# A change to a kernel

A Trainium2 kernel in Tile. Each change is traced through the code before it is run; then its result is given, and at the end why.

## The inputs

From the reference program:

~~~python
D_MODEL = 1024
BATCH = 1
SEQ = 2048
DEPTH = 1
CHUNK = 64
N_META = 16
D_MIX = D_MODEL
HEAD_DIM = 64
LRU_WIDTH = D_MIX // 4
LRU_HEADS = LRU_WIDTH // HEAD_DIM
CONV_A = 4
LRU_C = 8.0
FOX_WIDTH = D_MIX // 2
FOX_HEADS = FOX_WIDTH // HEAD_DIM
Q_BLOCK = 128
RWKV_WIDTH = D_MIX - LRU_WIDTH - FOX_WIDTH
RWKV_HEADS = RWKV_WIDTH // HEAD_DIM
W_RANK = 64
A_RANK = 64
G_RANK = 128
V_RANK = 32
GN_EPS = 64e-5
A_COLS = 2 * LRU_WIDTH
B_COLS = 3 * FOX_WIDTH + FOX_HEADS
C_COLS = 3 * RWKV_WIDTH + W_RANK + A_RANK + G_RANK
D_IN = A_COLS + B_COLS + C_COLS
C_SPLITS = (RWKV_WIDTH, 2 * RWKV_WIDTH, 3 * RWKV_WIDTH, 3 * RWKV_WIDTH + W_RANK, 3 * RWKV_WIDTH + W_RANK + A_RANK)
D_FF = 2816
CONV_F = 3
EPS = 1e-6
kernel_name = "hybrid_lru_fox_rwkv7_stream_block"
~~~

The reference program's inputs, by name, type and shape:

~~~text
x: float32 [1, 2048, 1024]
meta_tokens: float32 [16, 1024]
norm_mix_pre: float32 [1, 1024]
norm_mix_post: float32 [1, 1024]
norm_ffn_pre: float32 [1, 1024]
norm_ffn_post: float32 [1, 1024]
w_in: float32 [1, 1024, 3080]
w_out: float32 [1, 1024, 1024]
lru_conv_w: float32 [1, 4, 256]
lru_conv_b: float32 [1, 256]
lru_gate_a_w: float32 [1, 4, 64, 64]
lru_gate_a_b: float32 [1, 256]
lru_gate_x_w: float32 [1, 4, 64, 64]
lru_gate_x_b: float32 [1, 256]
lru_lambda: float32 [1, 256]
fox_f_bias: float32 [1, 8]
rwkv_mu: float32 [1, 1024]
rwkv_w0: float32 [1, 256]
rwkv_w_up: float32 [1, 64, 256]
rwkv_a0: float32 [1, 256]
rwkv_a_up: float32 [1, 64, 256]
rwkv_g_up: float32 [1, 128, 256]
rwkv_v0: float32 [0, 256]
rwkv_v_down: float32 [0, 256, 32]
rwkv_v_up: float32 [0, 32, 256]
rwkv_k_k: float32 [1, 256]
rwkv_k_a: float32 [1, 256]
rwkv_r_k: float32 [1, 4, 64]
rwkv_ln_w: float32 [1, 256]
rwkv_ln_b: float32 [1, 256]
ffn_up: float32 [1, 1024, 5632]
ffn_conv: float32 [1, 3, 5632]
ffn_down: float32 [1, 2816, 1024]
~~~

## The kernel

This version passes the check below. Parts that the changes do not touch are left out, as marked.

~~~python
from contextlib import ExitStack, nullcontext
import concourse.bass as bass
import concourse.tile as tile
from concourse import mybir
from concourse.masks import make_identity
from concourse._compat import with_exitstack
F32 = mybir.dt.float32
F32R = mybir.dt.float32r
BF16 = mybir.dt.bfloat16
I32 = mybir.dt.int32
AF = mybir.ActivationFunctionType
ALU = mybir.AluOpType
# ... lines 13 to 15 left out
P = 128
D = 1024
KD = D // P
META = 16
SEQ = 2048
# ... lines 21 to 27 left out
class Core:
    def __init__(self, tc, ctx):
        self.tc = tc
        self.nc = tc.nc
        self.ctx = ctx
        self.uid = 0
        nc = self.nc
        self.const = ctx.enter_context(tc.tile_pool(name="const", bufs=1))
        self.ident = self.const.tile([P, P], F32, name="ident")
# ... lines 37 to 43 stand in the diff
        return f"{s}_{self.uid}"
    def evac(self, out, src):
        self.flip ^= 1
        if self.flip:
            self.acted = self.nc.scalar.activation(out, src, AF.Copy)
        else:
            self.nc.vector.tensor_copy(out, src)
    def row_bcast(self, vec, name):
        n = vec.shape[0]
        t = self.const.tile([P, n], F32, name=name)
        self.nc.sync.dma_start(t[:], vec.rearrange("(o n) -> o n", o=1).broadcast_to([P, n]))
        return t
RSQRT_SEED = float(0x5F3759DF)
def rsqrt(nc, y, x, t, each=None):
    stt = nc.vector.scalar_tensor_tensor
    nc.vector.tensor_scalar(y.bitcast(I32), x.bitcast(I32), -0.5, RSQRT_SEED, op0=ALU.mult, op1=ALU.add)
    for i in range(3):
        stt(t, y, -0.5, y, op0=ALU.mult, op1=ALU.mult)
        nc.vector.tensor_tensor(t, t, x, op=ALU.mult)
        if each is not None and i == 2:
# ... lines 64 to 88 left out
def rstd_of(core, v, src, width, junk):
    ss = v[:, 4:5]
    if core.root:
        half = width // 2
        sums = ss, v[:, 5:6]
        for i, acc in enumerate(sums):
            cs = slice(half * i, half * i + half)
            core.nc.scalar.activation(junk[:, cs], src[:, cs], AF.Square, accum_out=acc)
        return rstd_root(core, v, sums, width)
    core.nc.scalar.activation(junk, src, AF.Square, accum_out=ss)
    if core.power is not None:
        ms, y = v[:, 0:1], v[:, 2:3]
        core.nc.vector.tensor_scalar(ms, ss, 1.0 / width, EPS, op0=ALU.mult, op1=ALU.add)
# ... lines 102 to 111 stand in the diff
        rs = rstd_of(core, v[:rows], xt[:rows], D, junk[:rows])
    nc.vector.scalar_tensor_tensor(xt[:rows], xt[:rows], rs, gain[:rows], op0=ALU.mult, op1=ALU.mult)
    transpose_split(core, psum, xt, rows, pieces)
def transpose_split(core, psum, xt, rows, pieces):
    nc = core.nc
    for k0 in range(0, KD, 4):
        ps = psum.tile([P, 4, P], F32, tag="mm", name=core.n("pst"))
        for k in range(4):
            nc.tensor.transpose(
                ps[:, k, :rows], xt[:rows, (k0 + k) * P : (k0 + k + 1) * P], core.ident[:rows, :rows]
            )
# ... lines 123 to 130 stand in the diff
    load_parts(core, raws, src, hi[:], lo[:])
    return hi, lo
def load_parts(core, raws, src, hi, lo, behind=()):
    pool, tag, bufs = raws
    raw = pool.tile(list(hi.shape), F32, tag=tag, name=core.n("raw"), bufs=bufs)
    core.loaded = core.nc.sync.dma_start(raw[:], src)
    with ExitStack() as order:
        for ins in behind:
            order.enter_context(core.tc.issue_after(ins.ins))
        core.rounded = core.nc.scalar.activation(hi, raw[:], AF.Copy)
    core.nc.vector.tensor_tensor(lo, raw[:], hi, op=ALU.subtract)
# ... lines 142 to 145 left out
def w_in_tokens(part):
    tiles = [(0, META)] + [(META + P * i, P) for i in range(SEQ // P)]
    cuts = ((0, 4, 7), (7, 10, 13), (13, 15, 17))[part]
    return [tiles[a:e] for a, e in zip(cuts, cuts[1:])]
def w_in_norm(core, pools, psum, x, meta, gain, part):
    blocks = []
    for b, tl in enumerate(w_in_tokens(part)):
        t0 = tl[0][0]
        n = sum(r for _, r in tl)
        hi = pools["xn"].tile([P, KD, n], F32R, tag=f"xh{b}", name=core.n("xh"))
        lo = pools["xn"].tile([P, KD, n], F32R, tag=f"xl{b}", name=core.n("xl"))
        blocks.append((t0, n, tl, hi, lo))
    def tile(block, s, rows):
        t0, _, _, hi, lo = block
        src = meta if s < META else x[s - META : s - META + rows, :]
        late = part == 1 and (s, rows) not in blocks[0][2][:2]
        after = (lambda: core.tc.issue_after(core.rounded.ins)) if late else nullcontext
        norm_transpose(core, pools, psum, src, rows, gain, [(hi, lo, s - t0, 0, rows)], after)
    core.unturned = []
    for block in blocks:
        for s, rows in block[2]:
            if block is blocks[1]:
                core.unturned.append((block, s, rows))
            else:
                tile(block, s, rows)
    core.turn_tile = lambda: tile(*core.unturned.pop(0))
# ... lines 172 to 184 stand in the diff
        core.turns += part == 2
        pl, tags = (pools["nt"], ("nt_x", "nt_x")) if core.turns % 4 > 1 else (pools["w"], ("wh", "wl"))
        pair = [pl.tile([P, KD, P], F32R, tag=tag, name=core.n(s)) for s, tag in zip(("wh", "wl"), tags)]
    for t, kept in zip(pair, w_in_kept(scr, c0)):
        t = t[:].rearrange("p k c -> p (k c)").bitcast(F32)
        core.loaded = core.nc.sync.dma_start(*((kept, t) if part == 0 else (t, kept)))
    return pair
def w_in_step(core, pools, psum, weights, block, kind, c0, scr):
    nc = core.nc
    wh, wl = weights
    st = pools["st"]
    t0, n, tl, hi, lo = block
    ps = psum.tile([P, 512], F32, tag="mm", name=core.n("psp"))
    for k in range(KD):
        mm3(nc, ps[:, :n], wh[:, k], wl[:, k], hi[:, k], lo[:, k], k == 0, k == KD - 1)
    if kind in ("q", "k"):
        sc = 0.125 if kind == "q" else 1.0
        r0 = c0 - (512 if kind == "q" else 1024)
        oh = st.tile([P, 400], F32R, tag="sth", name=core.n("sth"))
        ol = st.tile([P, 400], F32R, tag="stl", name=core.n("stl"))
        core.acted = nc.scalar.activation(oh[:, :n], ps[:, :n], AF.Copy, scale=sc)
        nc.vector.scalar_tensor_tensor(ol[:, :n], ps[:, :n], sc, oh[:, :n], op0=ALU.mult, op1=ALU.subtract)
        nc.sync.dma_start(scr[kind + "h"][r0 : r0 + P, t0 : t0 + n], oh[:, :n].bitcast(F32))
        nc.sync.dma_start(scr[kind + "l"][r0 : r0 + P, t0 : t0 + n], ol[:, :n].bitcast(F32))
# ... lines 209 to 211 left out
    if kind != "v":
        r0 = c0 if kind == "a" else c0 - 2056 + A_ROWS
# ... lines 214 to 218 left out
        for i, (s, rows) in enumerate(tl):
# ... lines 220 to 234 left out
def w_in_gate(core, pools, psum, w_in, blocks, scr, part):
    nc = core.nc
    c0 = 2048
    home, tag = (("us", "us"), ("nt", "nt_x"), ("w", "wh"))[part]
    w = pools[home].tile([P, KD, P], F32R, tag=tag, name=core.n("fw"))
    flat, kept = w[:].rearrange("p k c -> p (k c)").bitcast(F32), w_in_kept(scr, 3 * D)[0]
    if part == 0:
        raw = pools["st"].tile([P, KD, 8], F32, tag="stv", name=core.n("fraw"))
        nc.sync.dma_start(raw[:], w_in[:, c0 : c0 + 8].rearrange("(k p) c -> p k c", p=P))
        nc.vector.memset(w[:].bitcast(F32), 0.0)
        nc.scalar.activation(w[:, :, 0:8], raw[:], AF.Copy)
        nc.vector.tensor_tensor(w[:, :, 32:40], raw[:], w[:, :, 0:8], op=ALU.subtract)
# ... lines 247 to 249 left out
    def products(t0, n, tl, hi, lo):
        ps = psum.tile([P, 512], F32, tag="mm", name=core.n("psf"))
        for k in range(KD):
            nc.tensor.matmul(ps[:, :n], w[:, k], hi[:, k], start=k == 0, stop=False)
            nc.tensor.matmul(ps[:, :n], w[:, k], lo[:, k], start=False, stop=k == KD - 1)
        a = pools["st"].tile([8, 400], F32, tag="sth", name=core.n("fa"))
        nc.scalar.activation(a[:, :n], ps[32:40, :n], AF.Copy)
# ... lines 257 to 260 left out
def w_in_part(core, pools, psum, w_in, blocks, scr, part):
    gate = w_in_gate(core, pools, psum, w_in, blocks, scr, part)
    units = [("c", 2056 + P * i) for i in range(8)] + [("a", P * i) for i in range(4)]
    units += [(s, c + P * i) for s, c in (("k", 1024), ("v", 1536), ("q", 512)) for i in range(4)]
    waiting = [None]
    def step(*args):
        after = w_in_step(core, pools, psum, *args, scr)
        if waiting[0]:
            waiting[0]()
        waiting[0] = after
# ... lines 271 to 277 stand in the diff
        gate(*block)
        yield i > 0
        for w, kind, c0 in firsts:
            step(w, block, kind, c0)
            if core.unturned:
                core.turn_tile()
            yield i > 0
        while core.unturned:
            core.turn_tile()
    del units[: len(firsts)]
    for kind, c0 in units[:-2]:
        w = w_in_weights(core, pools, w_in, c0, scr, part)
        for block in blocks:
            step(w, block, kind, c0)
            yield block is blocks[-1]
    last = [(w_in_weights(core, pools, w_in, c0, scr, part), kind, c0) for kind, c0 in units[-2:]]
    for block in blocks:
        for w, kind, c0 in last:
            step(w, block, kind, c0)
            yield kind == "q" and c0 == last[-1][2]
def scratch(tc, ctx, core):
    dr = ctx.enter_context(tc.tile_pool(name="scr", bufs=1, space=DRAM))
    scr = {
# ... lines 301 to 307 left out
        "mix": dr.tile([D, T], F32, name="scr_mix"),
        "h": dr.tile([T, D], F32, name="scr_h"),
        "ff": dr.tile([FF, SEQ], F32, name="scr_ff"),
        "part": dr.tile([SEQ, D], F32, name="scr_part"),
        "us": dr.tile([NFF, P, 4 * 512], F32, name="scr_us"),
        "wo": dr.tile([KD, 2, P, D], F32, name="scr_wo"),
        "wk": dr.tile([3 * D // P + 1, 2, P, D], F32, name="scr_wk"),
# ... lines 315 to 317 left out
        scr[s] = dr.tile([512, T], F32, name="scr_" + s)
# ... lines 319 to 327 left out
    core.future = c.tile([META, META], F32, name="future")
    core.futureb, core.identb = (c.tile([P, P], BF16, name=s) for s in ("futureb", "identb"))
# ... lines 330 to 335 left out
    core.ones_row = c.tile([1, P], F32, name="ones_row")
    nc.vector.memset(core.ones_row[:], 1.0)
    core.ccol = c.tile([P, NKT, NH], F32, name="ccol")
    nc.vector.memset(core.ccol[:], 0.0)
    core.cref = c.tile([P, NKT, NH], F32, name="cref")
    core.ncref = c.tile([1, NKT, NH], F32, name="ncref")
    core.ctail = c.tile([NH, META], F32, name="ctail")
    nc.vector.memset(core.ctail[:], 0.0)
    core.ones_col = c.tile([P, 1], F32R, name="ones_col")
    nc.vector.memset(core.ones_col[:].bitcast(F32), 1.0)
    core.ones_64 = c.tile([META, 64], F32, name="ones_64")
    nc.vector.memset(core.ones_64[:], 1.0)
    core.ones_8 = c.tile([NH, 1], F32, name="ones_8")
    nc.vector.memset(core.ones_8[:], 1.0)
def gate_block(core, R, f_bias, scr, tl):
    nc = core.nc
    t0, n = tl[0][0], sum(r for _, r in tl)
    if t0 == 0:
        core.fb = core.const.tile([NH, 1], F32, name="fb")
        nc.sync.dma_start(core.fb[:], f_bias.rearrange("(h o) -> h o", o=1))
# ... lines 356 to 362 stand in the diff
    nc.scalar.activation(a, a, AF.Ln, bias=1.0)
    nc.vector.tensor_scalar(x, x, core.fb[:], 0.0, op0=ALU.add, op1=ALU.min)
    nc.vector.tensor_tensor(x, x, a, op=ALU.subtract)
    o = META if t0 else 0
    call = R.t([NH, 512], "sq")[:, : o + n]
    c = call[:, o:]
    if o:
        nc.vector.tensor_copy(call[:, :o], core.ctail[:])
    nc.vector.tensor_tensor_scan(
# ... lines 372 to 375 left out
    nc.scalar.activation(ch, c, AF.Copy, scale=-1.0)
    nc.vector.scalar_tensor_tensor(cl, c, -1.0, ch, op0=ALU.mult, op1=ALU.subtract)
# ... lines 378 to 380 left out
    ps = R.pe()
# ... lines 382 to 386 left out
        ps = R.pe()
# ... lines 388 to 390 left out
    ps = R.pe()
# ... lines 392 to 396 left out
    nc.scalar.activation(core.ncref[:, js].rearrange("p j h -> p (j h)"), ps[0:1, :w], AF.Copy, scale=-1.0)
class Attn:
    ONES = 1
    def __init__(self, core, pool, psum, more, scr):
        self.core, self.pool, self.psum, self.more, self.scr = core, pool, psum, more, scr
# ... lines 402 to 426 left out
    def fixed(self, q, k, ones):
        if q is not None:
# ... lines 429 to 431 left out
        if k is not None:
# ... lines 433 to 452 left out
    def keys(self, h, nt):
        nc, scr = self.nc, self.scr
        n = META + P * (nt - 1)
# ... lines 456 to 472 left out
        def values():
            nc.sync.dma_start(v1[:, : nt - 1], scr["v"][: n - META, r].rearrange("(j p) d -> p j d", p=P))
            nc.sync.dma_start(v1[:META, nt - 1], scr["v"][n - META : n, r])
# ... lines 476 to 478 left out
        nc, core, scr = self.nc, self.core, self.scr
        k1, k2, v1 = keys
        r = slice(64 * h, 64 * h + 64)
        t0, n, ref = META + 512 * b, 512, 4 * b
# ... lines 483 to 494 left out
        for i, (qo, rows, prior) in enumerate(qt):
# ... lines 496 to 513 left out
        ps = self.mx()
# ... lines 515 to 527 left out
    def meta(self, pool):
        nc, core, scr = self.nc, self.core, self.scr
# ... lines 530 to 537 left out
        for t, r0, src in ((k2, 0, "kh"), (q3, 0, "qh"), (k1, 0, "kh"), (k1, 64, "kl"), (q1, 0, "qh"), (q1, 64, "qh"), (q2, 0, "ql")):
            nc.sync.dma_start(t[r0 : r0 + 64].bitcast(F32), heads(src))
# ... lines 540 to 545 left out
        ps = eight(self.mx(), META)
# ... lines 547 to 556 left out
        nc.vector.scalar_tensor_tensor(sh[:, 0], sh[:, 0], -1.0, ref, op0=ALU.mult, op1=ALU.subtract)
        tt(sh[:, 1], ref, col, op=ALU.subtract)
        yield
        ps = self.mx()
# ... lines 561 to 563 left out
        ps = eight(self.mx(), META)
# ... lines 565 to 589 left out
    def weights(self, h, b, keys, queries, fill):
        nc, core, scr = self.nc, self.core, self.scr
        k1, k2, v1 = keys
        q1, q2, bias = queries
        t0, n = META + 512 * b, 512
# ... lines 595 to 602 left out
        def group_scores(group):
            nonlocal done
            out = []
            for jj in range(0, len(group), 2):
# ... lines 607 to 610 left out
                for j, rows, c0, mw, mo in group[jj : jj + 2]:
                    w, ks = n - c0, P * j
                    ps = self.ps("sc", 2)
                    nc.tensor.matmul(ps[:rows, :w], k1[:, ks : ks + rows], q1[:, c0:n], start=True, stop=False)
                    self.scored = nc.tensor.matmul(
                        ps[:rows, :w], k2[:, ks : ks + rows], q2[:, c0:n], start=False, stop=True
# ... lines 617 to 626 left out
        def group_values(group, ps_, start, end):
# ... lines 628 to 631 left out
            for i, ((p, _), (j, rows, c0, mw, mo)) in enumerate(zip(ps_, group)):
                at = 64 * (i % 2)
                with core.tc.issue_after(self.scored.ins):
# ... lines 635 to 639 left out
                if i % 2 == 0 and i + 1 < len(group):
                    core.tc.add_manual_dep(
                        mm.ins, ps_[i + 1][1].ins.name,
# ... lines 643 to 658 left out
        def ending(po, acc):
            while len(self.later) > 8:
                self.later.pop(0)[2]()
            o, oh = self.t([64, 512], "o", bufs=4), self.t([64, 512], "oh")
            c1 = kt[1][2]
            nc.scalar.activation(oh[:, c1:n], po[64:128, c1:n], AF.Copy)
            if c1:
                nc.scalar.activation(o[:, :c1], po[0:64, :c1], AF.Copy)
# ... lines 667 to 672 left out
            def single():
                ps = self.mx()
                nc.tensor.matmul(ps[0:1, :n], core.ones_col[:].bitcast(F32), acc[:, :n], start=True, stop=True)
                core.acted = nc.scalar.activation(acc[0:1, :n], ps[0:1, :n], AF.Copy)
                queue.dma_start(scr["den"][h : h + 1, ts], acc[0:1, :n])
                queue.dma_start(dcol[:, :g], scr["den"][h, ts].rearrange("(p c) -> p c", c=g))
            def total():
                ah, al = (self.t([P, 512], "oh", F32R) for _ in range(2))
                core.acted = nc.scalar.activation(ah[:, :n], acc[:, :n], AF.Copy)
                nc.gpsimd.tensor_tensor(al[:, :n], acc[:, :n], ah[:, :n], op=ALU.subtract)
# ... lines 683 to 685 left out
                nc.scalar.activation(acc[0:1, :n], ps[0:1, :n], AF.Copy)
                queue.dma_start(scr["den"][h : h + 1, ts], acc[0:1, :n])
                queue.dma_start(dcol[:, :g], scr["den"][h, ts].rearrange("(p c) -> p c", c=g))
            def invert():
# ... lines 690 to 692 left out
                queue.dma_start(rb[0][:, :n], scr["rden"][h : h + 1, ts].broadcast_to([64, n]))
# ... lines 694 to 697 left out
            for d, f in zip(self.DELAYS, (single if queue is nc.gpsimd else total, invert, scale)):
# ... lines 699 to 711 left out
    def flush(self):
# ... lines 713 to 715 left out
        while self.loads:
            self.loads.pop(0)()
# ... lines 718 to 722 left out
    def tick(self):
        self.clock += 1
        while self.later and self.later[0][0] <= self.clock:
            with self.core.tc.issue_after(self.reduced.ins):
                self.later.pop(0)[2]()
        if self.clock % 2:
            with self.core.tc.issue_after(self.reduced.ins):
                next(self.beside, None)
    AHEAD = 2
    def run(self, pool, third):
        self.queue = self.nc.sync
        ready = []
        for half, bs in enumerate(((0, 1), (2, 3))):
            if half:
                self.rear(third, "k2_2")
                self.beside = self.meta(pool)
            for h in range(NH):
                self.wide = (half, h) >= WIDE
                keys = self.keys(h, 4 * bs[-1] + 5)
                for b in bs:
# ... lines 743 to 746 left out
                    if len(ready) == self.AHEAD:
                        self.weights(*ready.pop(0), fill)
# ... lines 749 to 763 left out
        while len(self.later) > 1:
            self.later.pop(0)[2]()
def columns(core, pool, psum, vecs, name, out=None):
    nc = core.nc
    total = sum(v.shape[0] for v in vecs)
    if out is None:
        out = core.const.tile([P, total], F32, name=name)
    at = 0
    rows = pool.tile([P, P], F32, tag="colrows", name=core.n("rows"))
    todo = list(vecs)
    done = 0
    while todo:
        v = todo.pop(0)
# ... lines 777 to 864 left out
class Rwkv:
# ... lines 866 to 871 left out
        self.core, self.pool, self.dpool, self.psum, self.epsum = core, pool, dpool, psum, epsum
        self.scr, self.k = scr, k
# ... lines 874 to 882 left out
        raw = self.t([P, 2, 260], "raw", bufs=2)[:, :, : c1 - c0]
# ... lines 884 to 887 left out
        raw = self.raw(C0R + row, c0 - 1, c0 + n)
# ... lines 889 to 897 left out
        c0 = PAD + self.start(b)
        nc, k, core = self.nc, self.k, self.core
# ... lines 900 to 916 left out
        for rows, s, out in ((slice(0, 64), "w0_h", sig), (slice(64, 128), "a0_h", av)):
# ... lines 918 to 927 left out
        rows = min(P, n)
        spans = [(q, p) for q in range(n // rows) for p in range(2)]
        ps = self.pe()
# ... lines 931 to 946 left out
        ps = both(self.pe())
# ... lines 948 to 977 left out
        ps = self.pe()[:, : 2 * n]
# ... lines 979 to 982 left out
    def chunks(self, b, nch, sg, rav, bk, wc, bon):
        nc, k, core = self.nc, self.k, self.core
# ... lines 985 to 990 left out
        for c0 in range(0, m2, 4):
# ... lines 992 to 1056 left out
        xt, xr, u1, x1 = (xu[:, i] for i in range(4))
# ... lines 1058 to 1079 left out
        ps = bank(32)
# ... lines 1081 to 1083 left out
        tt(u1, ps, m1.to_broadcast([P, m2, 32]), op=ALU.mult)
        yield
        ps = bank(32)
# ... lines 1087 to 1091 left out
        ps = bank(32)
# ... lines 1093 to 1099 left out
        ps = bank(32)
# ... lines 1101 to 1106 left out
        ps = bank(32)
# ... lines 1108 to 1113 left out
        ps = bank(64)
# ... lines 1115 to 1155 left out
        gain = self.ps().rearrange("p (c a t) -> p c a t", a=2, t=64)
# ... lines 1157 to 1183 left out
        mean, ss, r1, t0 = (sm[:R_, i] for i in range(4))
# ... lines 1185 to 1234 left out
        t0 = self.start(b) + a
# ... lines 1236 to 1281 left out
    t0 = max(0, Rwkv.start(b))
    n = min(T, Rwkv.start(b + 1)) - t0
    c0 = PAD + t0
# ... lines 1285 to 1299 left out
        ps = R.pe()
# ... lines 1301 to 1331 left out
        self.core, self.pools, self.wide, self.turn = core, pools, False, -1
# ... lines 1333 to 1340 left out
def w_out_split(core, pool, w_out, scr):
    for k in range(KD):
        raw = pool.tile([P, D], F32, tag="nt_x", name=core.n("raw"))
        with core.tc.issue_after(core.loaded.ins):
            core.nc.sync.dma_start(raw[:], w_out[k * P : (k + 1) * P, :])
        yield
        hi, lo = (pool.tile([P, D], F32R, tag="nt_x", name=core.n("wo")) for _ in range(2))
        with core.tc.issue_after(core.acted.ins):
            core.nc.scalar.activation(hi[:], raw[:], AF.Copy)
        core.nc.vector.tensor_tensor(lo[:], raw[:], hi[:], op=ALU.subtract)
        with core.tc.issue_after(core.loaded.ins):
            for i, t in enumerate((hi, lo)):
                core.nc.sync.dma_start(scr["wo"][k, i], t[:].bitcast(F32))
        yield
def w_out_load(core, pool, scr):
    nc = core.nc
    wh = pool.tile([P, KD, D], F32R, tag="woh", name="woh", bufs=1)
    wl = pool.tile([P, KD, D], F32R, tag="wol", name="wol", bufs=1)
# ... lines 1359 to 1362 left out
def w_out_tile(core, pool, psum, scr, w, x, meta, gain, s, rows, v, after=(), behind=()):
# ... lines 1364 to 1368 left out
    with ExitStack() as order:
        for ins in after:
            order.enter_context(core.tc.issue_after(ins.ins))
        load_parts(core, (pool, "wr", 1), mixed, mh[:, :, :rows], ml[:, :, :rows], behind)
    xt = pool.tile([P, D], F32, tag="wx", name=core.n("wx"))
    nc.sync.dma_start(xt[:rows], meta[s : s + rows, :] if s < META else x[s - META : s - META + rows, :])
    halves = []
    for c in range(2):
        ps = psum.next()
# ... lines 1378 to 1381 left out
    junk = pool.tile([P, D], BF16, tag="jk", name=core.n("jk"), bufs=1)
    add_normed(core, pool, halves, rows, gain, xt, [junk[:, 512 * c : 512 * c + 512] for c in range(2)])
    nc.sync.dma_start(scr["h"][s : s + rows, :], xt[:rows])
    return rstd_of(core, v[:rows], xt[:rows], D, junk[:rows]) if v is not None else None
def add_normed(core, pool, halves, rows, gain, x, junk):
# ... lines 1387 to 1391 left out
    if core.root:
        r1 = rstd_root(core, v[:rows], (s0, s1), D)
    else:
        nc.vector.tensor_tensor(s0, s0, s1, op=ALU.add)
        r1 = rstd_from(nc, v[:rows], s0, D, core.apart)
    for c in range(2):
        cs = slice(512 * c, 512 * c + 512)
        y = halves[c][:rows]
        nc.vector.scalar_tensor_tensor(y, y, r1, gain[:rows, cs], op0=ALU.mult, op1=ALU.mult)
        core.finished = nc.vector.tensor_tensor(x[:rows, cs], x[:rows, cs], y, op=ALU.add)
def add_scaled(core, pool, halves, gain, x, junk):
# ... lines 1403 to 1407 left out
    for c, y in enumerate(halves):
        nc.vector.tensor_tensor(y, y, gain[:, 512 * c : 512 * c + 512], op=ALU.mult)
    r1 = rstd_root(core, v, sums, D)
# ... lines 1411 to 1418 left out
HK = KD // 2
# ... lines 1420 to 1425 left out
def ffn_fetch(core, pool, scr, s, rows):
    xt = pool.tile([P, D], F32, tag="nt_x", name=core.n("xt"))
    t0 = s + META - HALO
    core.nc.sync.dma_start(xt[:rows], scr["h"][t0 : t0 + rows, :])
    return xt
def ffn_norm(core, psum, xt, s, rows, rs, gain, quarters, sup, after=nullcontext):
    nc = core.nc
    with after():
        nc.vector.scalar_tensor_tensor(xt[:rows], xt[:rows], rs[:rows], gain[:rows], op0=ALU.mult, op1=ALU.mult)
    for half in range(2):
        ps = psum.tile([P, 4, P], F32, tag="mm", name=core.n("pst"))
        for k in range(HK):
            k0 = P * (HK * half + k)
            nc.tensor.transpose(ps[:, k, :rows], xt[:rows, k0 : k0 + P], core.ident[:rows, :rows])
# ... lines 1440 to 1453 left out
def ffn_sums(core, q, after=nullcontext):
    q["t3"] = q["b0"]
    for k in range(HK):
        for o, x, y in (("t1", "b0", "a0"), ("t2", "b1", "t1"), ("t3", "b1", "b0"), ("t4", "a1", "t2")):
            with after():
                core.nc.gpsimd.tensor_tensor(q[o][:, k], q[x][:, k], q[y][:, k], op=ALU.subtract)
            yield
def split(core, hi, lo, src, eng=None):
    core.nc.scalar.activation(hi, src, AF.Copy)
    (eng or core.nc.vector).tensor_tensor(lo, src, hi, op=ALU.subtract)
def ffn_operand(core, pools, q, i):
    core.slot = (getattr(core, "slot", -1) + 1) % len(pools)
# ... lines 1466 to 1469 left out
def up_sums(core, pool, w_up, scr, js):
# ... lines 1471 to 1473 left out
    for j, z in ((j, n * i) for j in js for i in range(2)):
# ... lines 1475 to 1480 left out
        for o, x, y in ((v0, g0, v0), (g0, v1, g0), (g1, g1, g0)):
            tt(o, x, y, op=ALU.subtract)
# ... lines 1483 to 1485 left out
def down_sums(core, raws, w_down, scr, after):
    nc = core.nc
    for k in range(DOWN_PAIRS):
        l0, r0, l1, r1 = q = [raws.tile([P, 512], F32, tag="uq", name=core.n("ds")) for _ in range(4)]
# ... lines 1490 to 1492 left out
        for i, (o, x, y) in enumerate(((l0, r0, l0), (r0, r1, r0), (r1, r1, l0), (l1, l1, r1))):
            with after():
                nc.gpsimd.tensor_tensor(o[:], x[:], y[:], op=ALU.subtract)
# ... lines 1496 to 1498 left out
SUM_OF = {"s1": ("v0", "v1", ALU.add), "s2": ("s1", "g0", ALU.subtract), "s4": ("g1", "s2", ALU.subtract),
          "s3": ("g0", "v0", ALU.subtract)}
class UpWeights:
    def __init__(self, core, raws, ring, w_up, scr, j, sup):
        self.core, self.raws, self.ring, self.w_up, self.scr, self.j = core, raws, ring, w_up, scr, j
        self.own = sup == 0 and j not in EARLY
        self.raw = {s: self.load(s) for s in ("g0", "v0", "v1", "g1")} if self.own else {}
    def new(self):
        return self.raws.tile([P, HK, P], F32, tag="uq", name=self.core.n("uq"))
    def load(self, s):
        raw, j = self.new(), self.j
        if s in SUMS:
            src = self.kept(s)
        else:
            r0, c0 = 512 * int(s[1]), FF * (s[0] == "v") + P * j
            src = self.w_up[r0 : r0 + 512, c0 : c0 + P].rearrange("(k p) c -> p k c", p=P)
        self.core.nc.sync.dma_start(raw[:], src)
# ... lines 1516 to 1519 left out
    def operand(self, i):
        core, s = self.core, OPERANDS[i][0]
# ... lines 1522 to 1530 left out
        self.ring.append(self.ring.pop(0))
# ... lines 1532 to 1547 left out
def ffn_up(core, raws, ring, pool, banks, w_up, cw, scr, between, tokens):
# ... lines 1549 to 1552 left out
    ahead = UpWeights(core, raws, ring, w_up, scr, 0, 0)
# ... lines 1554 to 1558 left out
    def conv(src, u, j, n):
        y = pool.tile([P, FBLK], F32, tag="uy", name=core.n("uy"), bufs=UY)
        cc = u * NFF + j
        core.taken = nc.scalar.activation(y[:, :n], src[:, 2 : n + 2], AF.Copy, scale=cw[:, 88 + cc : 89 + cc])
        for i in (1, 0):
            core.conved = stt(
                y[:, :n], src[:, i : n + i], cw[:, 44 * i + cc : 44 * i + cc + 1], y[:, :n], op0=ALU.mult, op1=ALU.add
# ... lines 1566 to 1570 left out
        core.pooled = nc.gpsimd.tensor_tensor(v[:, :n], g[:, :n], v[:, :n], op=ALU.mult)
        nc.sync.dma_start(scr["ff"][P * j : P * j + P, b0 : b0 + n], v[:, :n])
    for at, (sup, j) in enumerate(units):
# ... lines 1574 to 1578 left out
        if more:
            ahead = UpWeights(core, raws, ring, w_up, scr, *units[at + 1][::-1])
        ws_next, bank = [], {}
        turn ^= 1
        for i, (name, (_, _, at_)) in enumerate(PRODUCTS.items()):
# ... lines 1584 to 1590 left out
            behind = nullcontext()
            if name in ("p1", "p5", "p6"):
                t = s({"p1": "ga", "p5": "vb", "p6": "u2"}[name])
                copied = nc.scalar.activation(t, ps, AF.Copy)
                ga, vb, u2 = (t, None, None) if name == "p1" else (ga, t, None) if name == "p5" else (ga, vb, t)
                if at == 0:
                    behind = core.tc.issue_after(copied.ins)
            with behind:
# ... lines 1599 to 1620 left out
            else:
                src = ps
                if not more:
                    src = s("ga")
                    nc.scalar.activation(src, ps, AF.Copy)
                va = conv(src, 1, j, n[0])
# ... lines 1627 to 1637 left out
def down_operands(core, raw, slot, w_down, scr, k, some=range(len(DOWN_PRODUCTS))):
    out, of = [], list(DOWN_PRODUCTS.values())
    for i in some:
        s, t = of[i][1], raw()
        if s in DOWN_SUMS:
            a = 512 * DOWN_SUMS.index(s)
            src = scr["ds"][k, :, a : a + 512]
        else:
            r0, c0 = P * (2 * k + int(s[1])), 512 * (s[0] == "r")
            src = w_down[r0 : r0 + P, c0 : c0 + 512]
        core.nc.sync.dma_start(t, src)
# ... lines 1649 to 1652 left out
class Down:
    def __init__(self, core, spool, fpool, rpool, epool, psum, scr, gain, out):
        self.core, self.spool, self.fpool, self.rpool, self.epool, self.psum = core, spool, fpool, rpool, epool, psum
        self.scr, self.gain, self.out = scr, gain, out
    def side(self, k, pair):
        core, nc = self.core, self.core.nc
        u = self.fpool.tile([P, 8, P], F32, tag="u", name=core.n("u"))
        src = self.scr["ff"][2 * P * k : 2 * P * (k + 1), 2 * P * pair : 2 * P * (pair + 1)]
        self.loaded = nc.sync.dma_start(
            u[:, 0:4].rearrange("p (j i) t -> p j (i t)", j=2), src.rearrange("(j p) t -> p j t", p=P)
# ... lines 1663 to 1670 left out
        tt(s2, s1, a0, op=ALU.subtract)
        tt(s3, a0, b0, op=ALU.subtract)
        tt(s4, a1, s2, op=ALU.subtract)
# ... lines 1674 to 1678 left out
    def pair(self, pair, ks, weights, ahead, rest=None, stored=False, following=None):
        core, nc = self.core, self.core.nc
        tt = nc.vector.tensor_tensor
        ps = {s: self.bank() for s in DOWN_PRODUCTS}
        if rest:
            ps["rb"] = self.bank()
        def products(k, side, some):
            for (name, (s, _)), wk in list(zip(DOWN_PRODUCTS.items(), weights(k)))[some]:
                last = k == ks[-1] and not (rest and name in ("p2", "p3", "p4"))
                mm3(nc, ps[name][:], *side[s], wk[:, 0], wk[:, 1], k == ks[0], last, stored)
        kept = []
        for i, k in enumerate(ks):
# ... lines 1691 to 1695 left out
            while kept and not (rest and following is None and k == ks[-2]):
                products(*kept.pop(0))
            if stored and i == DOWN_STORED:
                for name, half in zip(("p4", "rb", "p2", "p3"), self.parts):
                    if name == "rb":
                        nc.scalar.activation(ps[name][:], half[:], AF.Copy)
                    else:
                        tt(ps[name][:], ps[name][:], half[:], op=ALU.add)
            if following is not None and k == ks[-DOWN_FETCH]:
                with core.tc.issue_after(self.loaded.ins):
# ... lines 1706 to 1716 left out
        nc.scalar.activation(la, ps["p1"][:], AF.Copy)
        nc.scalar.activation(rb, ps["p5"][:], AF.Copy)
        nc.scalar.activation(lb, ps["p7"][:], AF.Copy)
# ... lines 1720 to 1728 left out
    def fetch(self, pair):
        out = []
        for i, c in ((0, 0), (0, 512), (1, 0), (1, 512)):
            t0 = P * (2 * pair + i)
            t = self.rpool.tile([P, 512], F32, tag="dq", name=self.core.n("pt"))
            self.core.nc.sync.dma_start(t[:], self.scr["part"][t0 : t0 + P, c : c + 512])
            out.append(t)
        return out
    def rows(self, pair):
        out = []
        for i in range(2):
            t0 = META + P * (2 * pair + i)
            t = self.spool.tile([P, D], F32, tag="hx", name=self.core.n("hx"))
# ... lines 1742 to 1744 left out
    def first(self, pair, ks, weights, ahead):
        nc = self.core.nc
        for i, halves in zip((1, 0), self.pair(pair, ks, weights, ahead)):
            t0 = P * (2 * pair + i)
            for c, y in enumerate(halves):
                nc.sync.dma_start(self.scr["part"][t0 : t0 + P, 512 * c : 512 * c + 512], y)
    def second(self, pair, ks, weights, ahead, rest, stored, following):
        core, nc = self.core, self.core.nc
        a, b, junk = self.pair(pair, ks, weights, ahead, rest, stored, following)
        with core.tc.issue_after(self.loaded.ins):
            hx = self.rows(pair)
        for i, halves in ((0, b), (1, a)):
            t0 = P * (2 * pair + i)
            for c, done in enumerate(add_scaled(core, self.spool, halves, self.gain, hx[i], junk)):
                if following is None:
                    nc.sync.dma_start(self.out[t0 : t0 + P, 512 * c : 512 * c + 512], done)
            if following is not None:
# ... lines 1762 to 1768 left out
class Beside:
# ... lines 1770 to 1773 left out
    def step(self):
        while self.gens:
# ... lines 1776 to 1778 left out
            except StopIteration:
                self.gens.pop(0)
# ... lines 1781 to 1790 left out
def recurrences(core, R, lk, f_bias, scr, blocks, part):
# ... lines 1792 to 1794 left out
    for b in ((0, 1, 2), (3, 4, 5), (6, 7, 8))[part]:
# ... lines 1796 to 1801 left out
_INS = [
    "x", "meta_tokens", "norm_mix_pre", "norm_mix_post", "norm_ffn_pre", "norm_ffn_post", "w_in", "w_out",
# ... lines 1804 to 1807 left out
_OUTS = [((1, SEQ, D), "float32")]
@with_exitstack
def hybrid_block_kernel(ctx: ExitStack, tc: tile.TileContext, args, out):
    a = {s: v[0] if s != "meta_tokens" else v for s, v in args.items()}
    nc = tc.nc
    core = Core(tc, ctx)
    scr = scratch(tc, ctx, core)
    x, meta = a["x"], a["meta_tokens"]
# ... lines 1816 to 1820 left out
    def pool(es, name, bufs, **kw):
        return es.enter_context(tc.tile_pool(name=name, bufs=bufs, **kw))
    right = {"side": "right"}
    early = {"reuse_waits": "tile"}
    def spread(pl, vec, name):
        t = pl.tile([P, D], F32, tag=name, name=name)
        nc.sync.dma_start(t[:], vec.rearrange("(o n) -> o n", o=1).broadcast_to([P, D]))
        return t
    rsv = base.tile([P, 6 * len(FFN_TILES)], F32, name="rsv")
    cw = base.tile([P, 3 * 2 * NFF], F32, name="ffn_cols")
    with ExitStack() as p1:
        core.const = pool(p1, "const1", 1)
        dp = pool(p1, "dp", 2, space=DRAM)
        rec = ExitStack()
        ps_rw = pool(rec, "ps_rw", 2, space=PSUM, **right)
        ps_ae = pool(rec, "ps_ae", 1, space=PSUM, **right)
        rc = pool(rec, "rc", 1, **right)
        gp = pool(rec, "gp", 1, **right)
# ... lines 1839 to 1851 stand in the diff
                units = w_in_part(core, pools, ps_mm, a["w_in"], blocks, scr, part)
                for i in range(READY if part == 0 else 0):
# ... lines 1854 to 1860 stand in the diff
                    for r in range(0, A_ROWS + C_ROWS, P):
                        with tc.issue_after(core.powered.ins):
                            nc.gpsimd.dma_start(scr["p"][r : r + P, 0:PAD], zeros[:])
                    with tc.issue_after(core.powered.ins):
# ... lines 1865 to 1871 stand in the diff
                        {
                            s[5:]: (v.rearrange("h d -> (h d)") if s == "rwkv_r_k" else v)
                            for s, v in a.items() if s.startswith("rwkv_")
                        },
                    )
                    lk = lru_consts(
                        core, gp, ps_ae,
                        {
                            "conv_w": a["lru_conv_w"], "conv_b": a["lru_conv_b"], "ga_w": a["lru_gate_a_w"],
# ... lines 1881 to 1886 left out
                    p1c.close()
                    R = Rwkv(core, rp, dp, ps_rw, ps_ae, scr, rk)
                    beside = Beside(PACE)
                i = READY + 1 if part == 0 else 1
                for whole in units:
                    if whole and i == READY + 1:
                        beside.add(recurrences(core, R, lk, a["fox_f_bias"], scr, blocks, part))
# ... lines 1894 to 1896 left out
                    if part == 1 and i > 1:
                        next(split_out, None)
                    if part and i % 2 == 0:
                        with tc.issue_after(core.loaded.ins):
                            next(sums, None)
                    i += 1
                run(sums) if part == 2 else None
                if part < 2:
                    following = w_in_norm(core, pools, ps_mm, x, meta, g_pre, part + 1)
                else:
                    core.power = None
# ... lines 1908 to 1921 left out
    with ExitStack() as p3:
# ... lines 1923 to 1926 left out
        g_fpre = spread(gf, a["norm_ffn_pre"], "g_fpre")
# ... lines 1928 to 1934 left out
        with p2:
            ps_wo.append(pool(p2, "ps_wo2", 1, space=PSUM, **right))
            banks = Banks(core, [(ps_f[0], "up", 3), (ps_wo[0], "wo", 2), (ps_wo[1], "wo", 1)])
            g_post = spread(pool(p2, "gpost", 1, **right), a["norm_mix_post"], "g_post")
# ... lines 1939 to 1943 left out
            for i, (f, rows) in enumerate(FFN_TILES):
                with tc.issue_after(at.steps[-2].ins) if i in HELD else nullcontext():
                    rs[i] = w_out_tile(
                        core, wp, banks, scr, w, x, meta, g_post, f + META - HALO, rows,
# ... lines 1948 to 1953 left out
                if i == LATE:
                    with tc.issue_after(core.finished.ins):
                        at.later.pop()[2]()
                for _ in range(NORMS if i > LATE else 0):
                    if todo:
                        q, f, rows = todo.pop(0)
                        xt = ffn_fetch(core, np_, scr, f, rows)
                        ffn_norm(core, ps_n, xt, f, rows, rs[q], g_fpre, quarters[0], 0)
# ... lines 1962 to 1968 left out
        def fetch():
            if todo:
                q, f, rows = todo.pop(0)
                fetched.append((q, f, rows, ffn_fetch(core, np_, scr, f, rows)))
        def slot():
            down.append(down.pop(0))
            home = down[-1]
            return home.tile([P, 2, 512], F32R, tag="dw", name=core.n("dw")) if hasattr(home, "tile") else home
        def between(sup, j):
# ... lines 1978 to 1994 left out
            elif fetched:
                q, f, rows, xt = fetched.pop(0)
                fetch()
                behind = lambda: tc.issue_after(core.conved.ins)
                if rs[q] is None:
# ... lines 2000 to 2002 left out
                    for half, acc in enumerate(sums_):
                        with tc.issue_after(core.taken.ins):
                            nc.scalar.activation(
                                junk[:rows], xt[:rows, 512 * half : 512 * half + 512], AF.Square, accum_out=acc
                            )
                    with behind():
                        rs[q] = rstd_root(core, v, sums_, D)
                ffn_norm(core, ps_n, xt, f, rows, rs[q], g_fpre, quarters[sup], sup, behind)
                if not fetched:
                    sums.append(ffn_sums(core, quarters[sup], lambda: tc.issue_after(core.pooled.ins)))
# ... lines 2013 to 2015 left out
        later = down_sums(core, tmp, a["ffn_down"], scr, lambda: tc.issue_after(core.pooled.ins))
# ... lines 2017 to 2020 left out
    with ExitStack() as p4:
# ... lines 2022 to 2025 left out
        g_fpost = dpe.tile([P, D], F32, tag="gain", name="g_fpost")
# ... lines 2027 to 2034 left out
        ended = core.taken.ins, core.conved.ins
        def weights(k):
            have = ws.setdefault(k, [])
            if len(have) < len(DOWN_PRODUCTS):
                raw = lambda: dwr.tile([P, 512], F32, tag="dq", name=core.n("raw"))[:]
                with ExitStack() as behind:
                    for ins in ended if k in range(*DOWN_HELD) else ():
                        behind.enter_context(tc.issue_after(ins))
# ... lines 2043 to 2046 left out
        for i in range(2):
            rest.append(dwn.tile([P, 2, D], F32R, tag=f"r{i}", name=core.n("dwn")))
        for pair in range(pairs - 1):
            def ahead(i):
                if pair == DOWN_REST and i == DOWN_AHEAD:
                    for i, t in enumerate(rest):
                        at = P * (2 * DOWN_PAIRS + i)
                        with tc.issue_after(steps.loaded.ins):
                            load_parts(core, (dpo, "hx", None), a["ffn_down"][at : at + P, :], t[:, 0], t[:, 1])
            steps.first(pair, range(DOWN_CUT), weights, ahead)
            if pair == 1:
                gain = a["norm_ffn_post"].rearrange("(o n) -> o n", o=1).broadcast_to([P, D])
                nc.sync.dma_start(g_fpost[:], gain)
        def ahead(i):
            k = DOWN_CUT + i - DOWN_AHEAD
            if k in range(DOWN_CUT, DOWN_PAIRS):
                with tc.issue_after(steps.loaded.ins):
# ... lines 2064 to 2068 left out
def kernel(**inputs):
# ... lines 2070 to 2076 left out
    for name in _INS:
        a = _np.ascontiguousarray(inputs[name])
        arrays[f"in_{name}_dram"] = a
        args[name] = nc.dram_tensor(
            f"in_{name}_dram", a.shape, _mybir.dt.from_np(a.dtype), kind="ExternalInput"
        ).ap()
    shape, dtype = _OUTS[0]
    out = nc.dram_tensor("out_0_dram", shape, _mybir.dt.from_np(_np.dtype(dtype)), kind="ExternalOutput").ap()
# ... lines 2085 to 2088 left out
~~~

## The check

Each version is built for the chip and then run in the instruction-level simulator with its race detector on. The run must end, and the outputs must be finite and agree with the reference within bounds. A version can fail by a data race, a semaphore race, a deadlock, NaN or inf, wrong values, a read of memory that it has not written, or a refusal by the build. The simulator fills memory that was never written with NaN and refuses most reads of bytes that still belong to an earlier tile. Tile gives a tile its slot at its first write; tiles of one tag take their slots in the order in which the code first writes them, while other ready work may be reordered; a deadlock over slots is found when the kernel is built.

## Change 1, to the kernel above

~~~diff
--- before.py
+++ after.py
@@ -37,7 +37,7 @@
         make_identity(nc, self.ident[:])
         self.flip = 0
         self.root = self.apart = False
-        self.power = None
+        self.power, self.held = None, []
         self.turns = 0
     def n(self, s):
         self.uid += 1
@@ -102,10 +102,13 @@
         core.powered = core.nc.gpsimd.tensor_tensor(y, ms, core.power[: ms.shape[0], :], op=ALU.pow)
         return y
     return rstd_from(core.nc, v, ss, width, core.apart)
+def token_load(core, pools, src, rows):
+    xt = pools["nt"].tile([P, D], F32, tag="nt_x", name=core.n("xt"))
+    core.nc.sync.dma_start(xt[:rows], src)
+    return xt
 def norm_transpose(core, pools, psum, src, rows, gain, pieces, after=nullcontext):
     nc = core.nc
-    xt = pools["nt"].tile([P, D], F32, tag="nt_x", name=core.n("xt"))
-    nc.sync.dma_start(xt[:rows], src)
+    xt = core.held.pop(0) if core.held else token_load(core, pools, src, rows)
     junk = pools["st"].tile([P, D], BF16, tag="stv", name=core.n("xj"))
     v = pools["nt"].tile([P, 6], F32, tag="rs", name=core.n("rs"))
     with after():
@@ -123,8 +126,8 @@
         ks = slice(k0, k0 + 4)
         for hi, lo, c, r0, n in pieces:
             ds_, ss_ = slice(c, c + n), slice(r0, r0 + n)
-            nc.scalar.activation(hi[:, ks, ds_], ps[:, :, ss_], AF.Copy)
-            nc.vector.tensor_tensor(lo[:, ks, ds_], ps[:, :, ss_], hi[:, ks, ds_], op=ALU.subtract)
+            core.high = nc.scalar.activation(hi[:, ks, ds_], ps[:, :, ss_], AF.Copy)
+            core.low = nc.vector.tensor_tensor(lo[:, ks, ds_], ps[:, :, ss_], hi[:, ks, ds_], op=ALU.subtract)
 def split_load(core, pool, raws, src, shape, tag):
     hi = pool.tile(shape, F32R, tag=tag + "h", name=core.n(tag + "h"))
     lo = pool.tile(shape, F32R, tag=tag + "l", name=core.n(tag + "l"))
@@ -172,13 +175,15 @@
     return blocks
 def w_in_kept(scr, c0):
     return scr["wk"][c0 // P]
-def w_in_weights(core, pools, w_in, c0, scr, part, raw=None):
+def w_in_weights(core, pools, w_in, c0, scr, part, raw=None, behind=False):
     src = w_in[:, c0 : c0 + P].rearrange("(k p) c -> p k c", p=P)
     if raw is not None:
         pair = hi, lo = [pools["w"].tile([P, KD, P], F32R, tag=s, name=core.n(s)) for s in ("wh", "wl")]
         core.loaded = core.nc.sync.dma_start(raw, src)
-        core.rounded = core.nc.scalar.activation(hi[:], raw, AF.Copy)
-        core.nc.vector.tensor_tensor(lo[:], raw, hi[:], op=ALU.subtract)
+        with core.tc.issue_after(core.high.ins) if behind else nullcontext():
+            core.rounded = core.nc.scalar.activation(hi[:], raw, AF.Copy)
+        with core.tc.issue_after(core.low.ins) if behind else nullcontext():
+            core.nc.vector.tensor_tensor(lo[:], raw, hi[:], op=ALU.subtract)
     elif part == 0:
         pair = split_load(core, pools["w"], (pools["nt"], "nt_x", None), src, [P, KD, P], "w")
     else:
@@ -271,7 +276,7 @@
     if part == 0:
         raws = pools["rp"].tile([P, 2, KD, P], F32, tag="rw_e", name=core.n("raw"))
     firsts = [
-        (w_in_weights(core, pools, w_in, c0, scr, part, *((raws[:, i],) if part == 0 else ())), kind, c0)
+        (w_in_weights(core, pools, w_in, c0, scr, part, *((raws[:, i], i > 0) if part == 0 else ())), kind, c0)
         for i, (kind, c0) in enumerate(units[: 2 if part < 2 else 1])
     ]
     for i, block in enumerate(blocks):
@@ -356,7 +361,8 @@
     def new(s, dt=F32):
         return R.t([NH, 400], s, dt)[:, :n]
     x = new("k")
-    nc.sync.dma_start(x, scr["f"][:, t0 : t0 + n])
+    with core.tc.issue_after(core.begun):
+        nc.sync.dma_start(x, scr["f"][:, t0 : t0 + n])
     a = new("r")
     nc.scalar.activation(a, x, AF.Abs, bias=core.fb[:])
     nc.scalar.activation(a, a, AF.Exp, scale=-1.0)
@@ -1839,13 +1845,15 @@
         rp = pool(rec, "rp", 1, **right)
         with ExitStack() as p1a:
             ps_mm = pool(p1a, "ps_mm", 5, space=PSUM)
-            g_pre = spread(pool(p1a, "gpre", 1), a["norm_mix_pre"], "g_pre")
+            gpre = pool(p1a, "gpre", 1)
             pools = {"xn": pool(p1a, "xn", 1), "nt": pool(p1a, "nt", 4), "w": pool(p1a, "w", 2), "st": pool(p1a, "st", 2)}
             pools["us"], pools["rp"] = pool(p1a, "us", 1), rp
             sums = up_sums(core, pools["us"], a["ffn_up"], scr, EARLY)
             split_out = w_out_split(core, pools["nt"], a["w_out"], scr)
             core.power = core.const.tile([P, 1], F32, name="power")
             nc.vector.memset(core.power[:], -0.5)
+            core.held = [token_load(core, pools, meta, META), token_load(core, pools, x[:P, :], P)]
+            g_pre = spread(gpre, a["norm_mix_pre"], "g_pre")
             following = w_in_norm(core, pools, ps_mm, x, meta, g_pre, 0)
             for part in range(3):
                 blocks = following
@@ -1854,7 +1862,7 @@
                     while not next(units):
                         pass
                     if i == 4:
-                        begun = core.loaded.ins
+                        core.begun = core.loaded.ins
                 if part == 0:
                     zeros = pools["st"].tile([P, PAD], F32, tag="sth", name="zeros")
                     nc.vector.memset(zeros[:], 0.0)
@@ -1865,7 +1873,7 @@
                         attn_consts(core)
                     shared, core.const = core.const, rc
                     p1c = ExitStack()
-                    p1c.enter_context(tc.issue_after(begun))
+                    p1c.enter_context(tc.issue_after(core.begun))
                     p1c.enter_context(tc.issue_after(core.powered.ins))
                     rk = rwkv_consts(
                         core, gp, ps_ae,
~~~

### Trace

**Step 1. The hunks.**
- `Core.__init__`: adds the attribute `held = []`.
- `token_load` is new. `norm_transpose` takes its `xt` (pool `nt`, tag `nt_x`, 4 slots) from `core.held` when that list is not empty.
- `transpose_split`: records the ACT copy as `core.high` and the DVE subtract as `core.low`.
- `w_in_weights`: new argument `behind`. The rounding to `hi` and the subtract to `lo` (tags `wh`, `wl`, 2 slots) get order edges.
- `w_in_part`: passes `(raws[:, i], i > 0)` in part 0.
- `gate_block`: the load of `x` from `scr["f"]` gets an edge to `core.begun`.
- Kernel body: the `gpre` pool is opened where it was, but its tile is written after two held loads. `begun` becomes `core.begun`.

**Step 2. Do the held tiles match their consumers?** The list is `[token_load(core, pools, meta, META), token_load(core, pools, x[:P, :], P)]`. `w_in_tokens(0)` gives cuts (0, 4, 7), so block 0 holds (0,16), (16,128), (144,128), (272,128) and block 1 holds three tiles. `w_in_norm` runs block 0 in order and puts block 1 in `core.unturned`.
- Trip 1: s=0, rows=16, source `meta`. `pop(0)` returns the tile with `xt[:16]` loaded from `meta`, which is whole because `args` leaves `meta_tokens` unindexed.
- Trip 2: s=16, rows=128, source `x[0:128, :]`. `pop(0)` returns exactly that.
- Trip 3: s=144. The list is empty, so `token_load` gets `x[128:256, :]`.
- The last deferred tile, in block 1, also finds an empty list, as do parts 1 and 2.

The meta tile is used only through `xt[:rows]`, including the transposes from `xt[:rows, ...]`, so rows 16 to 127, never written, are not read.

**Step 3. Slots of `nt_x`.** Could moving two first writes forward upset the ring? In trace order the tag gets meta, x0, x1, x2, then the deferred tiles and the raw tiles of `split_load`. The printed part-0 gate uses home `us`, and the two first weights use `rw_e` in `rp`. Nothing in `nt_x` is traced between the held pair and x1, because `up_sums` and `w_out_split` are generators not yet advanced. The order of first writes is thus the one before the change, and four slots take the first four tiles with no release needed. The held tiles are read before any fifth tile is traced, so no release waits on work behind it.

**Step 4. The late `g_pre`.** Its first reader is `scalar_tensor_tensor(..., gain[:rows], ...)` inside `w_in_norm`. The assignment `g_pre = spread(gpre, ...)` stands before that call, and the DMA writes all 128 partitions. The pool is still entered before `xn`, `nt`, `w`, `st`, so its place among the pools and its 4 KiB are unchanged. The other pools likewise receive tiles long after they are entered. The SP queue now issues the two token loads before the gain; neither depends on it.

**Step 5. Edges on the weight rounding.** Are `core.high` and `core.low` set when read? `w_in_part` is a generator. Its body starts at the first `next(units)`, after `w_in_norm(..., 0)` has transposed block 0. Both names therefore hold the last copy and subtract of tile (272,128). `firsts` has i=0 with `behind=False` and i=1 with `behind=True`.

Engines: `core.high` is `nc.scalar.activation` and the guarded instruction is too. `core.low` is `nc.vector.tensor_tensor` and so is its follower. Each edge stays on one engine, and each target is earlier in trace order.

Can a target wait for its follower? `core.high` needs PE transposes into `ps`, which need the DVE scaling, the Pool `pow`, the Square and the token load. None reads `wh`, `wl` or `rw_e`. PSUM: four tiles with two transposes groups each make eight `mm` uses over five banks. Each bank is freed by its own copy and subtract, which precede these edges. The first weights take the two slots of `wh` and `wl`, so no weight release is needed. The chain ends, and no cycle forms.

Could an order-only edge displace a real semaphore dependency? `core.high` writes `xh0` and the follower writes a `wh` slot from `raw`; they share no bytes. The `lo` subtract reads `hi` across engines, a dependency tracked from the accesses, and `core.low` writes `xl0`. Nothing that needed a semaphore lies between the pair.

**Step 6. The call forms.** In part 0, `*((raws[:, i], i > 0) ...)` fills `raw` and `behind`. In parts 1 and 2 the star expands to `()`, giving `raw=None`, `behind=False`. The later calls pass six arguments and go down unchanged branches. `nullcontext` is imported, and the conditional expression evaluates `core.high.ins` only when needed.

**Step 7. `core.begun`.** The assignment happens at `i == 4` in `range(READY ...)`. READY's value is not printed, but the old line `p1c.enter_context(tc.issue_after(begun))` needed the same assignment at the same spot. In part 0 the whole-yields begin with three from block 1 (gate and two firsts) for i=0,1,2, then one per later unit in `units[:-2]`. So i=4 falls on the second later unit, whose `core.loaded` is `core.nc.sync.dma_start(raw[:], src)` from `load_parts`, on SP and into `nt_x`.

`gate_block` is reached through `recurrences`, added to `beside` only at `i == READY + 1`, after the assignment; any call hidden in left-out lines is not judged. Its load is also on SP. The edge thus says "later SP DMA issues after earlier SP DMA".

Does it risk a cycle? `begun` needs a free `nt_x` slot, released by the normalised tiles or by earlier raws, none of which reads `scr["f"]` or the gate block's outputs. Does it have to give completion order? Issue order on SP does not give it, as the Trainium skill's page on DMA bandwidth and descriptors says. Nothing relies on it here: `begun` fills a weight buffer in `nt_x`, the new load fills R's tile `x`, and the read of `scr["f"]` after the gate's store is a separate tracked dependency on a DRAM tile, untouched by the edge.

**Step 8. Numerics and hazards.** No operand, shape, dtype, start partition or PSUM address changes in any instruction. The recorded handles alter nothing. `transpose_split` may overwrite `core.high` and `core.low` later, but the only reader is the part-0 second weight, traced before the deferred tiles turn. The rename leaves no printed use of the bare `begun`.

**Step 9. Forecast.** No fault was met. The riskiest new access is the use of preloaded tiles by position rather than by source. It is closed by the order of `w_in_tokens(0)`, (0,16) then (16,128), against the two-entry list. Next comes the edge to `core.high` in a freshly started generator, closed by `following = w_in_norm(...)` standing ahead of the first `next(units)`. The remaining risk is in left-out lines and in how the scheduler takes the extra edges. The version should pass.

Verdict before the run: it passes the check (chance of passing: 93 in 100).

### Result

The version passed the check. It also gave the right result on a Trainium2 chip.

## Why change 1 passed

A near version read memory that it had not written, or went out of bounds:

~~~text
RuntimeError: Attempt to read data for sbuf tensor g_pre_112 (id: 9) accessed memory that's uninitialized
~~~

From that version to this one:

~~~diff
--- before.py
+++ after.py
@@ -38,5 +38,5 @@
         self.flip = 0
         self.root = self.apart = False
-        self.power = self.gain = None
+        self.power, self.held = None, []
         self.turns = 0
     def n(self, s):
@@ -103,11 +103,11 @@
         return y
     return rstd_from(core.nc, v, ss, width, core.apart)
+def token_load(core, pools, src, rows):
+    xt = pools["nt"].tile([P, D], F32, tag="nt_x", name=core.n("xt"))
+    core.nc.sync.dma_start(xt[:rows], src)
+    return xt
 def norm_transpose(core, pools, psum, src, rows, gain, pieces, after=nullcontext):
     nc = core.nc
-    xt = pools["nt"].tile([P, D], F32, tag="nt_x", name=core.n("xt"))
-    nc.sync.dma_start(xt[:rows], src)
-    if core.gain is not None and rows == P:
-        core.gain()
-        core.gain = None
+    xt = core.held.pop(0) if core.held else token_load(core, pools, src, rows)
     junk = pools["st"].tile([P, D], BF16, tag="stv", name=core.n("xj"))
     v = pools["nt"].tile([P, 6], F32, tag="rs", name=core.n("rs"))
@@ -1846,7 +1846,5 @@
         with ExitStack() as p1a:
             ps_mm = pool(p1a, "ps_mm", 5, space=PSUM)
-            g_pre = pool(p1a, "gpre", 1).tile([P, D], F32, tag="g_pre", name="g_pre")
-            gain = a["norm_mix_pre"].rearrange("(o n) -> o n", o=1).broadcast_to([P, D])
-            core.gain = lambda: nc.sync.dma_start(g_pre[:], gain)
+            gpre = pool(p1a, "gpre", 1)
             pools = {"xn": pool(p1a, "xn", 1), "nt": pool(p1a, "nt", 4), "w": pool(p1a, "w", 2), "st": pool(p1a, "st", 2)}
             pools["us"], pools["rp"] = pool(p1a, "us", 1), rp
@@ -1855,4 +1853,6 @@
             core.power = core.const.tile([P, 1], F32, name="power")
             nc.vector.memset(core.power[:], -0.5)
+            core.held = [token_load(core, pools, meta, META), token_load(core, pools, x[:P, :], P)]
+            g_pre = spread(gpre, a["norm_mix_pre"], "g_pre")
             following = w_in_norm(core, pools, ps_mm, x, meta, g_pre, 0)
             for part in range(3):
~~~

The riskiest place is the moved write of `g_pre`. Its first reader is the `scalar_tensor_tensor` with `gain[:rows]` for the meta tile, which `w_in_norm(..., 0)` traces first with 16 rows. The new code runs `g_pre = spread(gpre, a["norm_mix_pre"], "g_pre")` before that call, and its DMA fills all 128 partitions, so Tile has a writer to order the read behind.

The near version loaded the gain from inside `norm_transpose`, under `if core.gain is not None and rows == P`. The meta tile has 16 rows, so that test failed and the tile read `gain[:16]` with no write traced. The load came only with the second tile. The message names `g_pre_112` as uninitialized, which fits those lines.

This version puts the two token loads ahead of the gain instead. `core.held` pops them in the order `w_in_tokens(0)` uses: (0, 16), then (16, 128). They are also the first two tiles of `nt_x`, which has four slots. The deciding rule, that a write must be traced before its reader, comes from the code's order and the message.

The trace in hindsight. The forecast was right. Step 4 decided it, placing the full-width write of `g_pre` before `w_in_norm`; step 2 closed the pairing of held tiles. One detail of step 7 is false: it takes `begun` to be the load `core.nc.sync.dma_start(raw[:], src)` that fills a buffer in `nt_x`. After `split_load`, `w_in_weights` sets `core.loaded` again in `for t, kept in zip(pair, w_in_kept(scr, c0))`, so in part 0 `begun` is the store of that unit's `wl` tile into `scr["wk"]`. It is still on SP and waits on that weight's own load, rounding, subtract and slots, none of which reads `scr["f"]`, so the step's conclusion stands. Recounted: block 0 has four tiles, giving eight `mm` uses over five banks; three whole-yields precede the later units, so `i == 4` is the second of them. Step 9 ranks the held tiles first, though the near version broke on the gain, which step 4 had already closed. Step 7 rests partly on left-out lines: READY's value and any other call of `gate_block`. The passing run settles that the new issue edges form no cycle in this build.

To carry over. When a load is moved or deferred to let others go first, find its first reader on the very first trip, including a short tile that a condition such as `rows == P` skips, and check that the write is traced before it.
